# A change to a kernel

A Trainium2 kernel in raw Bass. Each change is traced through the code before it is run; then its result is given, and at the end why.

## The inputs

From the reference program:

~~~python
D_MODEL = 1024
BATCH = 1
SEQ = 128
DEPTH = 1
DEC_BATCH = 1
DEC_SEQ = 1024
PAST_LEN = 128
GRID_W = 64
MLA_HEADS = 4
MLA_NOPE = 128
MLA_ROPE = 64
MLA_QK = MLA_NOPE + MLA_ROPE
MLA_V = 128
Q_RANK = 512
KV_RANK = 256
ROPE_AXIS = MLA_ROPE // 2
ROPE_BASE = 10000.0
Q_BLOCK = 128
RET_HEADS = 4
RET_DK = 128
RET_DV = 128
RET_CHUNK = 128
IN_SIZES = (Q_RANK, KV_RANK, MLA_ROPE, RET_HEADS * RET_DK, RET_HEADS * RET_DK, RET_HEADS * RET_DV, RET_HEADS * RET_DV)
IN_DIM = Q_RANK + KV_RANK + MLA_ROPE + 2 * RET_HEADS * RET_DK + 2 * RET_HEADS * RET_DV
MIX_DIM = MLA_HEADS * MLA_V + RET_HEADS * RET_DV
PEER_HEADS = 8
PEER_QDIM = 256
PEER_HALF = PEER_QDIM // 2
N_KEYS = 128
N_EXPERTS = N_KEYS * N_KEYS
PEER_TOPK = 16
PEER_BLOCK = 128
EPS = 1e-6
kernel_name = "hybrid_mla_retention_peer_diffusion_step"
~~~

The reference program's inputs, by name, type and shape:

~~~text
x_prompt: float32 [1, 128, 1024]
x_sample: float32 [1, 1024, 1024]
c: float32 [1, 1024]
cache_ckv: float32 [1, 1, 128, 256]
cache_krope: float32 [1, 1, 128, 64]
state_ret: float32 [1, 1, 2, 4, 128, 128]
c_ctx: float32 [1024]
w_ada: float32 [1, 1024, 6144]
b_ada: float32 [1, 6144]
norm1_w: float32 [1, 1024]
w_in: float32 [1, 1024, 2880]
q_norm_w: float32 [1, 512]
w_uq: float32 [1, 512, 768]
kv_norm_w: float32 [1, 256]
w_ukv: float32 [1, 256, 1024]
q_head_norm_w: float32 [1, 192]
k_head_norm_w: float32 [1, 192]
ret_decay_logit: float32 [1, 2, 4]
ret_gn_w: float32 [1, 512]
w_out: float32 [1, 1024, 1024]
norm2_w: float32 [1, 1024]
w_pq: float32 [1, 1024, 2048]
sub_keys1: float32 [1, 128, 128]
sub_keys2: float32 [1, 128, 128]
u_table: float32 [1, 16384, 1024]
v_table: float32 [1, 16384, 1024]
~~~

## The kernel

This version passes the check below. Parts that the changes do not touch are left out, as marked.

~~~python
import numpy as np
import concourse.bass as bass
from concourse import mybir
from contextlib import ExitStack
F32 = mybir.dt.float32
F32R = mybir.dt.float32r
U16 = mybir.dt.uint16
U32 = mybir.dt.uint32
BF16 = mybir.dt.bfloat16
ALU = mybir.AluOpType
ACT = mybir.ActivationFunctionType
AX = mybir.AxisListType
P = 128
D = 1024
KD = D // P
TILES = 9
CTX = TILES
T = TILES * P
HEADS = 4
# ... lines 20 to 31 left out
N_KEYS = 128
N_EXPERTS = N_KEYS * N_KEYS
GROUP = 3
SPARSE = 3
DENSE_AT = SPARSE * P
# ... lines 37 to 42 stand in the diff
    j, i = np.meshgrid(np.arange(P), np.arange(P), indexing="ij")
    k_scale = np.float32(P ** -0.5)
    grid = np.zeros((P, 2, P), np.float32)
# ... lines 46 to 74 left out
        self.eng, self.sem, self.base, self.n = eng, sem, 0, 0
# ... lines 76 to 81 left out
def tiles_in_two_stages(eng, pre, post):
# ... lines 83 to 85 left out
    with eng.Fori(0, 3) as k:
# ... lines 87 to 93 left out
def use_of(t, slot):
    if isinstance(t, int):
        return t // 2
    return (t - slot) // 2
class Mem:
    def __init__(self, nc, stack):
        self.nc, self.stack = nc, stack
    def sb(self, name, shape, dt=F32):
        return self.stack.enter_context(self.nc.sbuf_tensor(name, shape, dt))
    def ps(self, name, shape, dt=F32):
        return self.stack.enter_context(self.nc.psum_tensor(name, shape, dt))
def stage_modulation(nc, sem, m, keep, a):
# ... lines 106 to 122 left out
        sem(x) for x in ("sig_done", "cond_ready", "row_full", "row_free", "rows_done"))
    cols_full, gate_full, gate_free = sem("cols_full"), sem("gate_full"), sem("gate_free")
    dve_a, act_a, lg_ready, ln_in, ln_out, rel_done = (
        sem(x) for x in ("dve_a", "act_a", "lg_ready", "ln_in", "ln_out", "rel_done"))
# ... lines 127 to 129 left out
    with nc.Block() as block:
        @block.sync
        def _(sp):
            sp.dma_start(cT[:], a["cT"]).then_inc(small_in, 16)
            sp.dma_start(sel[:], a["sel"]).then_inc(small_in, 16)
            sp.dma_start(nw[:], a["norm_cols"]).then_inc(small_in, 16)
            sp.dma_start(logit[:], a["decay_logit"].partition_broadcast(P)).then_inc(small_in, 16)
            sp.dma_start(keep.grid[:], a["grid"]).then_inc(const_in, 16)
            sp.dma_start(keep.cols[:], a["cols"]).then_inc(const_in, 16)
            with sp.Fori(0, CHUNKS // 2) as k:
                for s in range(2):
                    sp.wait_ge(row_full, k * 2 + s + 1)
                    sp.dma_start(wada[s][:], wv[:, :, bass.ds(k * 1024 + s * 512, 512)]).then_inc(ada_in[s], 16)
                    sp.wait_ge(row_free, k * 2 + s + 1)
                    sp.dma_start(brow[s][:], a["b_ada"][bass.ds(k * 1024 + s * 512, 512)].partition_broadcast(2)).then_inc(bias_in[s], 16)
            for q in range(2):
                sp.dma_start(keep.w_raw[q][:], w_in_v[:, 2 * q:2 * q + 2, 0:CHUNK]).then_inc(keep.w_in_in[q], 16)
        @block.tensor
        def _(pe):
            pe.sem_inc(row_full, 2)
# ... lines 150 to 177 left out
        def _(dve):
            link = Links(dve, dve_a)
            dve.sem_inc(row_free, 2)
# ... lines 181 to 197 left out
            link(nc.vector.tensor_scalar(keep.dec[:, 2:4, :], keep.dec[:, 2:4, :], float(P ** -0.5), None, ALU.mult))
            with dve.Fori(0, CHUNKS // 2) as k:
                for s in range(2):
# ... lines 201 to 205 left out
                    dve.sem_inc(row_free, 1)
            dve.wait_ge(cols_full, 1)
            pc = pcol[:].rearrange("p (n k c) -> p n k c", n=4, k=KD)
            for i in range(2):
                for cond in range(2):
                    nc.vector.scalar_tensor_tensor(out=keep.mod[:, 2 * i, cond, :], in0=pc[:, 2 * i, :, cond], scalar=1.0,
                                                   in1=nw[:, i, :], op0=ALU.add, op1=ALU.mult)
# ... lines 213 to 218 left out
        def _(act):
            act.wait_ge(small_in, 64)
            nc.scalar.activation(sig[:], cT[:], ACT.Sigmoid).then_inc(sig_done, 1)
            nc.scalar.activation(dk[:, 0, :], logit[:], ACT.Abs).then_inc(act_a, 1)
            act.wait_ge(act_a, 1)
            nc.scalar.activation(dk[:, 0, :], dk[:, 0, :], ACT.Exp, scale=-1.0).then_inc(ln_in, 1)
            act.wait_ge(ln_out, 1)
            nc.scalar.activation(dk[:, 4, :], dk[:, 1, :], ACT.Ln).then_inc(act_a, 1)
            act.wait_ge(lg_ready, 1)
            act.wait_ge(const_in, 32)
            for n, (dirn, col) in enumerate(((0, 0), (1, 1), (0, 2), (1, 3))):
                nc.scalar.activation(keep.dec[:, n, :], keep.log_decay[:, dirn * 4:dirn * 4 + 4], ACT.Exp, scale=keep.cols[:, col:col + 1])
            nc.scalar.activation(keep.cdec[:], keep.log_decay[:], ACT.Exp, scale=keep.cols[:, 5:6]).then_inc(rel_done, 1)
def stage_project(nc, sem, m, keep, a):
    CHUNKS, PARTS = IN_DIM // CHUNK, 4
    KP = KD // PARTS
# ... lines 235 to 241 left out
    pT = [m.ps(f"pT{i}", [P, KD, P]) for i in range(2)]
    pz = [m.ps(f"pz{i}", [P, 512]) for i in range(3)]
    raws = [xt[0][:].rearrange("p (k c) -> p k c", k=KD), xt[1][:].rearrange("p (k c) -> p k c", k=KD),
            xn[:].rearrange("p (k c) -> p k c", k=KD), hT[:]]
    flat = keep.pairsT[:].rearrange("p r t -> p (r t)")
# ... lines 247 to 253 stand in the diff
    whi_full, w_full, z_full, z_read, ctx_in, waited = (
        sem(x) for x in ("whi_full", "w_full", "z_full", "z_read", "ctx_in", "split_waited"))
    xv = a["x"].rearrange("(t p) d -> t p d", p=P)
    w_in_v = a["w_in"].rearrange("(k p) n -> p k n", p=P)
    w_hi, w_lo = keep.w_hi, keep.w_lo
    u_rows = keep.u_rows.rearrange("(j i) d -> j i d", i=P)
    def chunks(eng, body):
        body(0, 0)
        with eng.Fori(0, (CHUNKS - 1) // 2) as k:
            body(k * 2 + 1, 1)
            body(k * 2 + 2, 0)
    with nc.Block() as block:
        @block.sync
        def _(sp):
            for t in range(2):
                sp.dma_start(xt[t][:], xv[t]).then_inc(x_in[t], 16)
            sp.dma_start(keep.z1[:, CTX, Q_RANK:Q_RANK + KV_RANK], a["cache_ckv"]).then_inc(ctx_in, 16)
            sp.dma_start(keep.z1[:, CTX, Q_RANK + KV_RANK:Z_ATT], a["cache_krope"]).then_inc(ctx_in, 16)
            def load(c, q):
# ... lines 273 to 283 stand in the diff
                load(1, q)
            sp.wait_ge(h_full, TILES)
            with sp.Fori(1, CHUNKS - 1) as c:
                for t in range(TILES - 1):
                    load_keys(c, t)
                    if t % 2:
                        load(c + 1, t // 2)
# ... lines 291 to 298 stand in the diff
        def _(pool):
            def split(c, s):
                if not (isinstance(c, int) and c == 0):
                    pool.wait_ge(z_full, c * TILES)
                for q in range(PARTS):
                    part, raw = slice(q * KP, (q + 1) * KP), keep.w_raw[q % 2]
                    pool.wait_ge(keep.w_in_in[q % 2], c * (PARTS // 2 * 16) + (q // 2 * 16 + 16))
                    pool.sem_inc(waited, 1)
                    nc.gpsimd.tensor_copy(w_hi[s][:, part, :], raw[:]).then_inc(whi_full, 1)
                    pool.wait_ge(whi_full, c * PARTS + q + 1)
                    nc.gpsimd.tensor_sub(w_lo[s][:, part, :], raw[:], w_hi[s][:, part, :].bitcast(F32)).then_inc(w_full, 1)
            chunks(pool, split)
        @block.scalar
        def _(act):
            act.sem_inc(z_read, 3)
# ... lines 314 to 319 left out
            def modulated(t):
# ... lines 321 to 325 left out
                for k in range(KD):
                    last = nc.scalar.activation(hT[:, k, :], pT[t % 2][:, k, :], ACT.Identity, scale=keep.mod[:, 0, c, k:k + 1],
                                                bias=keep.mod[:, 1, c, k:k + 1])
                last.then_inc(mod_full, 1)
            def evict(c, t):
                act.wait_ge(z_full, (c + 1) * TILES + t + 1)
                bank = pz[t % 3]
                if isinstance(c, int) and c < 2:
                    nc.scalar.activation(keep.z1[:, t, c * CHUNK:(c + 1) * CHUNK], bank[:, 0:CHUNK], ACT.Copy).then_inc(z_read, 1)
                    return
                if isinstance(c, int):
                    nc.scalar.activation(keep.z1[:, t, 2 * CHUNK:Z_ATT], bank[:, 0:CHUNK - CUT], ACT.Copy)
                    wait_count(act, z_out[t % 3], t // 3 * 16)
                    nc.scalar.activation(zs[t % 3][:, 0:CUT], bank[:, CHUNK - CUT:CHUNK], ACT.Copy).then_inc(z_read, 1)
# ... lines 340 to 342 left out
                act.wait_ge(z_out[t % 3], c * 48 + (t // 3 * 16 - 96))
                nc.scalar.activation(zs[t % 3][:], bank[:, 0:CHUNK], ACT.Copy).then_inc(z_read, 1)
# ... lines 345 to 354 stand in the diff
                    squares(t + 1)
                modulated(t)
# ... lines 357 to 366 left out
            with act.Fori(3, CHUNKS) as c:
                late_chunk(c)
        @block.vector
        def _(dve):
            def normalised(t):
# ... lines 372 to 376 left out
                nc.vector.tensor_scalar(xn[:], xt[s][:], st[s][:, 2:3], None, ALU.mult).then_inc(xn_full, 1)
            normalised(0)
            for t in range(TILES):
                if t + 1 < TILES:
                    normalised(t + 1)
                dve.wait_ge(mod_full, t + 1)
# ... lines 383 to 396 stand in the diff
        @block.tensor
        def _(pe):
            pe.sem_inc(z_full, TILES)
            pe.sem_inc(turned, 4)
            def transposed(t):
                pe.wait_ge(xn_full, t + 1)
                wait_count(pe, mod_full, t - 1)
                for k in range(KD):
                    last = nc.tensor.transpose(pT[t % 2][:, k, :], xn[:, k * P:(k + 1) * P], keep.ident)
                last.then_inc(T_full, 1)
            def multiply(c, s, t):
                pe.wait_ge(z_read, c * TILES + t + 1)
                for k in range(KD):
                    for n, (h, w) in enumerate(((h_hi, w_hi), (h_hi, w_lo), (h_lo, w_hi))):
# ... lines 411 to 424 stand in the diff
                    transposed(0)
                pe.wait_ge(w_full, c * PARTS + PARTS)
# ... lines 427 to 435 left out
def stage_qkv(nc, sem, m, keep, a):
# ... lines 437 to 458 left out
    pcq = m.ps("pcq", [P, 4, P])
    pckv = m.ps("pckv", [P, 512])
    pq = m.ps("pq", [P, 2, 512])
    pkv = m.ps("pkv", [P, 2, 512])
    pf = [m.ps(f"pf{i}", [P, 4, P]) for i in range(2)]
    w_in, z_sq, z_rms, z_rec, ckvn_full = (sem(x) for x in ("qkv_w_in", "z_sq", "z_rms", "z_rec", "ckvn_full"))
    zT_full, cqT_full, ckvT_full, qkv_full, v_kept, qk_kept = (
        sem(x) for x in ("zT_full", "cqT_full", "ckvT_full", "qkv_full", "v_kept", "qk_kept"))
# ... lines 467 to 470 left out
    def is_ctx(t):
        return isinstance(t, int) and t == CTX
    with nc.Block() as block:
        def all_tiles(eng, pre, heads, project, post):
# ... lines 475 to 482 left out
            with eng.Fori(0, 3) as k:
# ... lines 484 to 492 left out
        nothing = lambda t, s: None
        @block.gpsimd
        def _(pool):
            def copy(t):
                if not (isinstance(t, int) and t == 0):
                    pool.wait_ge(zT_full, t)
                nc.gpsimd.tensor_copy(cq[:], keep.z1[:, t, 0:Q_RANK]).then_inc(cq_full, 1)
            copy(0)
            with pool.Fori(1, TILES) as t:
                copy(t)
        @block.sync
        def _(sp):
            sp.dma_start(w_uq[:], a["w_uq"].rearrange("(k p) n -> p k n", p=P)).then_inc(w_in, 16)
            sp.dma_start(w_ukv[:], a["w_ukv"].rearrange("(k p) n -> p k n", p=P)).then_inc(w_in, 16)
            sp.dma_start(qncol[:], a["q_norm_cols"]).then_inc(w_in, 16)
            sp.dma_start(kvn[:], a["kv_norm"].partition_broadcast(P)).then_inc(w_in, 16)
            sp.dma_start(wqh[:], a["q_head_norm"].partition_broadcast(P)).then_inc(w_in, 16)
            sp.dma_start(wkh[:], a["k_head_norm"].partition_broadcast(P)).then_inc(w_in, 16)
            sp.dma_start(rope[:], a["rope"]).then_inc(w_in, 16)
            sp.dma_start(a["out"][3][0, 0], keep.z1[:, 0, Q_RANK + KV_RANK:Z_ATT]).then_inc(cache_out, 16)
            sp.wait_ge(ckvn_full, 1)
            sp.dma_start(a["out"][2][0, 0], ckvn[:]).then_inc(cache_out, 16)
            sp.wait_ge(cache_out, 32)
        @block.scalar
        def _(act):
# ... lines 518 to 532 left out
            def project(t, s):
                act.wait_ge(qkv_full, t + 1)
                nc.scalar.activation(keep.v_sb[:, t].rearrange("p (b h v) -> p b h v", b=2, h=2),
                                     pkv[:].rearrange("p b (h c) -> p b h c", h=2)[:, :, :, P:2 * P], ACT.Copy).then_inc(v_kept, 1)
# ... lines 537 to 549 left out
            def post(t, s):
                if not is_ctx(t):
                    act.wait_ge(f0_full, t + 1)
                    nc.scalar.activation(keep.qTn[:, :, bass.ds(t * P, P)], pf[0][:], ACT.Copy).then_inc(f0_read, 1)
# ... lines 554 to 556 left out
                nc.scalar.activation(keep.kTr[:, :, bass.ds(t * P, P)], pf[0][:, 2:4, :], ACT.Copy).then_inc(f2_read, 1)
            all_tiles(act, pre, heads, project, post)
        @block.vector
        def _(dve):
            link = Links(dve, dve_c)
            dve.wait_ge(w_in, 112)
            def pre(t, s):
                z = keep.z1[:, t]
                if not is_ctx(t):
# ... lines 566 to 572 left out
                    nc.vector.scalar_tensor_tensor(out=ckvn[:], in0=z[:, Q_RANK:Q_RANK + KV_RANK], scalar=st[s][:, 6:7],
                                                   in1=kvn[:], op0=ALU.mult, op1=ALU.mult).then_inc(ckvn_full, 1)
# ... lines 575 to 590 left out
            def heads(t, s):
# ... lines 592 to 612 left out
                else:
                    for h in range(HEADS):
                        last = nc.vector.scalar_tensor_tensor(out=qn[:, h, :], in0=qs[:, h, :], scalar=hst[:, 2, h:h + 1],
                                                              in1=wqh[:], op0=ALU.mult, op1=ALU.mult)
# ... lines 617 to 626 left out
        def _(pe):
            pe.wait_ge(w_in, 112)
            def pre(t, s):
                if not is_ctx(t):
                    pe.wait_ge(ckvn_full, t + 1)
                if not (isinstance(t, int) and t == 0):
# ... lines 633 to 636 left out
                else:
                    pe.wait_ge(cq_full, t + 1)
                    for k in range(4):
                        nc.tensor.transpose(pcq[:, k, :], cq[:, k * P:(k + 1) * P], keep.ident)
                for k in range(2):
                    src = z[:, Q_RANK + k * P:Q_RANK + (k + 1) * P] if is_ctx(t) else ckvn[:, k * P:(k + 1) * P]
                    last = nc.tensor.transpose(pckv[:, k * P:(k + 1) * P], src, keep.ident)
# ... lines 644 to 656 left out
            def post(t, s):
                pe.wait_ge(qk_ready, t + 1)
                if not (isinstance(t, int) and t == 0):
                    pe.wait_ge(f2_read, t)
                    pe.wait_ge(f1_read, t)
                if not is_ctx(t):
                    for h in range(HEADS):
                        last = nc.tensor.transpose(pf[0][:, h, :], qn[:, h, 0:NOPE], keep.ident)
                    last.then_inc(f0_full, 1)
                for h in range(HEADS):
                    last = nc.tensor.transpose(pf[1][:, h, :], kn[:, h, :], keep.ident)
                last.then_inc(f1_full, 1)
                if not is_ctx(t):
                    pe.wait_ge(f0_read, t + 1)
                    for b in range(2):
                        nc.tensor.transpose(pf[0][:, b, :], qr[:, 2 * b:2 * b + 2, :].rearrange("p h c -> p (h c)"), keep.ident)
                for b in range(2):
                    last = nc.tensor.transpose(pf[0][:, 2 + b, :], kr[:, 2 * b:2 * b + 2, :].rearrange("p h c -> p (h c)"), keep.ident)
                last.then_inc(f2_full, 1)
            all_tiles(pe, pre, nothing, project, post)
def stage_attention(nc, sem, m, keep, a):
    KT = TILES
    qcn = m.sb("qcn", [P, HEADS, P])
    qcr = m.sb("qcr", [P, 2, P])
    probs = [m.sb(f"probs{i}", [P, KT * P]) for i in range(2)]
    pT_sb = m.sb("pT_sb", [P, KT, P])
# ... lines 683 to 689 stand in the diff
                         "o_full", "rec_done", "o_read"))
    def spans(t):
# ... lines 692 to 698 stand in the diff
                for h in range(HEADS):
                    if not (isinstance(t, int) and t == 0):
                        pool.wait_ge(s_full, (t - 1) * HEADS + h + 1)
                    if h % 2 == 0:
                        if not (isinstance(t, int) and t == 0):
                            pool.wait_ge(s_full, (t - 1) * HEADS + h + 2)
                        nc.gpsimd.tensor_copy(qcr[:, h // 2, :], keep.qTr[:, h // 2, bass.ds(t * P, P)])
                    nc.gpsimd.tensor_copy(qcn[:, h, :], keep.qTn[:, h, bass.ds(t * P, P)]).then_inc(q_full, 1)
            copy(0)
            copy(1)
            with pool.Fori(2, TILES) as t:
                copy(t)
        @block.tensor
        def _(pe):
            def scores(t, h):
                n = t * HEADS + h
                cuts, _, k0 = spans(t)
                pe.wait_ge(q_full, n + 1)
                if not (isinstance(n, int) and n == 0):
                    pe.wait_ge(s_read, n)
                r = slice((h % 2) * ROPE, (h % 2 + 1) * ROPE)
                for lo, hi in cuts:
# ... lines 721 to 745 stand in the diff
                        scores(t, h + 1)
# ... lines 747 to 752 stand in the diff
                tile(t)
            tile(TILES - 1, more=False)
        @block.scalar
        def _(act):
            def exps(t, h):
# ... lines 758 to 760 left out
                nc.scalar.activation(probs[h % 2][:, 0:kts * P], ps_s[:, 0:kts * P], ACT.Exp, scale=SCALE, bias=sst[h % 2][:, 1:2],
                                     accum_out=sst[h % 2][:, 2:3]).then_inc(p_full, 1)
                act.wait_ge(p_full, n + 1)
                act.sem_inc(s_read, 1)
            def evict(t, h):
                n = t * HEADS + h
                _, kts, _ = spans(t)
                act.wait_ge(t_full, n + 1)
                if kts > 4:
# ... lines 770 to 782 stand in the diff
                tile(t)
            tile(TILES - 1, more=False)
        @block.vector
        def _(dve):
            def maxima(t, h):
                n = t * HEADS + h
                _, kts, _ = spans(t)
                dve.wait_ge(s_full, n + 1)
# ... lines 791 to 807 stand in the diff
                        maxima(t, h + 1)
                    elif more:
                        maxima(t + 1, 0)
                    evict(t, h)
            maxima(0, 0)
            tile(0)
            with dve.Fori(1, TILES - 1) as t:
                tile(t)
            tile(TILES - 1, more=False)
def wait_count(eng, sem, count):
    if not isinstance(count, int) or count > 0:
        eng.wait_ge(sem, count)
def stage_retention(nc, sem, m, keep, a):
# ... lines 821 to 843 left out
    bank_q, bank_k, bank_qf, bank_qb, bank_a, bank_s = (
        m.ps(f"bank_{x}", [P, HEADS, P]) for x in ("q", "k", "qf", "qb", "a", "s"))
    bank_o = [m.ps(f"bank_o{i}", [P, HEADS, P]) for i in range(2)]
# ... lines 847 to 849 left out
        sem(x) for x in ("qf_full", "qb_full", "kf_full", "ret_qT", "ret_kT", "ret_qfT", "ret_qbT"))
    t1_full, t2_full, a_full, aT_full, o_full, st_full, sf_next, sig_full, sg_full = (
        sem(x) for x in ("ret_t1", "ret_t2", "ret_a", "ret_aT", "ret_o", "ret_st", "sf_next", "gate_sig", "gate_silu"))
    decays_full, waited = sem("decays_full"), sem("aggr_waited")
    var_full, std_full, mix_done, dve_d, fin_full, st_out = (
        sem(x) for x in ("ret_var", "ret_std", "ret_mix", "ret_dve", "fin_full", "st_out"))
    zd = keep.z_dram
    LINKS = 3
    with nc.Block() as block:
        @block.sync
        def _(sp):
            sp.dma_start(s_b[:, TILES - 1, :], a["state"][:, 1].rearrange("p h v -> p (h v)")).then_inc(s_in, 16)
            sp.dma_start(s_f[:], a["state"][:, 0].rearrange("p h v -> p (h v)")).then_inc(s_in, 16)
            sp.dma_start(gn[:], a["gn"].partition_broadcast(P)).then_inc(g_in, 16)
            sp.dma_start(chunk[:], a["chunk"]).then_inc(s_in, 16)
            for n in range(TILES - 2):
                if n >= 2:
                    sp.wait_ge(sb_upd, n - 1)
                sp.dma_start(kv[n % 2][:].rearrange("p a c -> p (a c)"), zd[TILES - 1 - n][:, HV:3 * HV]).then_inc(kv_in[n % 2], 16)
            def load(t, s):
                if not (isinstance(t, int) and t < 2):
                    sp.wait_ge(st_full, t - 1)
                    sp.wait_ge(sb_upd, TILES - 1)
                    sp.wait_ge(sg_full, t * 2 - 2)
                sp.dma_start(zt[s][:].rearrange("p a h c -> p (a h c)"), zd[t]).then_inc(z_in[s], 16)
            tiles_in_two_stages(sp, load, lambda t, s: None)
            sp.dma_start(keep.w_out[:], a["w_out"].rearrange("(k p) n -> p k n", p=P)).then_inc(keep.w_out_in, 16)
            sp.wait_ge(fin_full, 2)
            for d in range(2):
                sp.dma_start(a["out"][4][0, 0, d].rearrange("h k v -> k h v"), s_fin[:, d].rearrange("p (h v) -> p h v", h=HEADS)).then_inc(st_out, 16)
            sp.wait_ge(st_out, 32)
# ... lines 881 to 969 left out
        def _(act):
            act.wait_ge(s_in, 48)
            for n in range(8):
                last = nc.scalar.activation(decays[:, n, :], chunk[:, C_RELF + n // 4, :], ACT.Exp, scale=keep.log_decay[:, n:n + 1])
            last.then_inc(decays_full, 1)
            def pre(t, s):
                act.wait_ge(z_in[s], use_of(t, s) * 16 + 16)
                wait_count(act, mix_done, t)
                nc.scalar.activation(sg[s][:], zt[s][:, 3].rearrange("p h c -> p (h c)"), ACT.Sigmoid).then_inc(sig_full, 1)
                act.wait_ge(t1_full, t + 1)
                wait_count(act, a_full, t)
                nc.scalar.activation(qT[:], bank_q[:], ACT.Copy).then_inc(qT_full, 1)
                act.wait_ge(t2_full, t + 1)
                wait_count(act, o_full, t - 1)
                nc.scalar.activation(qfT[s][:], bank_qf[:], ACT.Copy).then_inc(qfT_full, 1)
            def post(t, s):
                act.wait_ge(var_full, t + 1)
                nc.scalar.activation(rs[:, 0, :], mv[:, :, 1], ACT.Sqrt, bias=keep.cols[:, 4:5]).then_inc(std_full, 1)
            tiles_in_two_stages(act, pre, post)
        @block.vector
        def _(dve):
            link = Links(dve, dve_d)
            dve.sem_inc(mix_done, 1)
            dve.sem_inc(sf_next, 1)
# ... lines 994 to 1021 left out
            def post(t, s):
# ... lines 1023 to 1027 left out
                dve.sem_inc(waited, 1)
# ... lines 1029 to 1049 left out
                nc.vector.tensor_mul(keep.mix[:, t, HV:2 * HV], on[:].rearrange("p h c -> p (h c)"), sg[s][:]).then_inc(mix_done, 1)
# ... lines 1051 to 1053 left out
def stage_scores(nc, sem, m, keep, a):
# ... lines 1055 to 1078 left out
    pT = m.ps("pT2", [P, KD, P])
# ... lines 1080 to 1092 left out
        sem(x) for x in ("mx_full", "mt_full", "mT_full", "po_full", "xt2_in", "x1_full", "x1_out", "ss2", "rms2", "rec2", "xn2_full"))
    ht_full, hs_full, h2_out, psc_full, sc_full, dve_t, e_in, e_out, pairs_full, pt_full, pairs_read, gated, idxf_full, step_full, hot_full, picked = (
        sem(x) for x in ("ht_full", "hs_full", "h2_out", "psc_full", "sc_full", "topk_dve", "e_in", "e_out",
                         "pairs_full", "pairsT_full", "pairs_read", "gated", "idxf_full", "step_full", "hot_full", "picked"))
# ... lines 1097 to 1100 left out
    with nc.Block() as block:
        @block.sync
        def _(sp):
# ... lines 1104 to 1108 left out
            def tile(t):
                if not (isinstance(t, int) and t == 0):
                    sp.wait_ge(x1_out, t * 16)
                    sp.wait_ge(xn_full, t)
                    sp.sem_inc(waited, 1)
# ... lines 1114 to 1137 left out
        def _(pool):
            pool.sem_inc(picked, 2)
            nc.gpsimd.tensor_copy(iota16[:], keep.grid[:, C_IOTA, 0:TOPK])
            nc.gpsimd.tensor_copy(starts[:], keep.cols[:, 6:6 + TOPK]).then_inc(e_in, 1)
            def mix_rows(t):
                wait_count(pool, mt_full, t)
                nc.gpsimd.tensor_copy(mx[:], keep.mix[:, t, :]).then_inc(mx_full, 1)
# ... lines 1145 to 1169 left out
        def _(pe):
            pe.sem_inc(pt_full, 1)
# ... lines 1172 to 1187 left out
            def transpose_h(t):
                pe.wait_ge(xn_full, t + 1)
                pe.wait_ge(mT_full, min(t + 2, TILES) if isinstance(t, int) else t + 2)
# ... lines 1191 to 1201 left out
            def pairs_to_columns(t):
                pe.wait_ge(pairs_full, t + 1)
                pe.wait_ge(mT_full, min(t + 4, TILES) if isinstance(t, int) else t + 4)
# ... lines 1205 to 1235 left out
        def _(act):
            def mix_columns(t):
                act.wait_ge(mt_full, t + 1)
                wait_count(act, po_full, t)
                nc.scalar.activation(mT[:], pT[:], ACT.Copy).then_inc(mT_full, 1)
            def norm(t):
# ... lines 1242 to 1246 left out
                nc.scalar.activation(xn[:], x1[:], ACT.Copy, scale=st[:, 2:3]).then_inc(xn_full, 1)
# ... lines 1248 to 1255 left out
            def keep_scores(t):
                act.wait_ge(psc_full, t + 1)
                wait_count(act, e_in, t + 1)
                nc.scalar.activation(sc[:], psc[:], ACT.Copy).then_inc(sc_full, 1)
# ... lines 1260 to 1262 left out
            def before():
# ... lines 1264 to 1266 left out
                for n in range(0, 2 * G, 2):
                    act.wait_ge(wc_full, n + 1)
                    nc.scalar.activation(wc[:, (n % 2) * 4:(n % 2) * 4 + 4, n // 2, :], psc[:, 4 * (n % 4):4 * (n % 4) + 4, :], ACT.Copy).then_inc(wc_read_a, 1)
# ... lines 1270 to 1282 left out
        def _(dve):
            link = Links(dve, dve_t)
            dve.sem_inc(pairs_read, 1)
# ... lines 1286 to 1293 left out
            def first_sort(t):
                dve.wait_ge(sc_full, t + 1)
                dve.sem_inc(waited, 1)
# ... lines 1297 to 1299 left out
            def second_sort(t):
# ... lines 1301 to 1307 left out
                dve.sem_inc(waited, 1)
                sixteen_best(cand, cand2, best, sel, PEER_HEADS)
            def weights(t):
# ... lines 1311 to 1328 left out
                nc.vector.tensor_tensor(pairs[:, 2], pairs[:, 2], sums[:, 1, :].unsqueeze(2).to_broadcast([P, PEER_HEADS, TOPK]), ALU.mult).then_inc(pairs_full, 1)
                dve.wait_ge(pt_full, t + 2)
                nc.vector.tensor_copy(keep.pairsT[:, :, bass.ds(t * P, P)], pT[:, 0:3, :]).then_inc(pairs_read, 1)
            def sixteen_best(x, rest, values, where, groups):
# ... lines 1333 to 1335 left out
                dve.sem_inc(waited, 1)
# ... lines 1337 to 1341 left out
                dve.sem_inc(waited, 1)
# ... lines 1343 to 1345 left out
                dve.sem_inc(waited, 1)
# ... lines 1347 to 1370 left out
class WeightSteps:
# ... lines 1372 to 1376 left out
        self.nc, self.keep, self.banks, self.base = nc, keep, banks, base
# ... lines 1378 to 1390 left out
        nc, keep = self.nc, self.keep
# ... lines 1392 to 1408 left out
    def scalar(self, act, n, s):
# ... lines 1410 to 1412 left out
        self.nc.scalar.activation(out.rearrange("p j b -> p b j"), self.pw[s % self.banks][:], ACT.Copy).then_inc(self.pw_read, 1)
    def store(self, eng, block):
        wait_count(eng, self.stored, block * 16)
        eng.sem_inc(self.wt_free, 1)
        eng.wait_ge(self.pw_read, block * self.PER_BLOCK + (self.PER_BLOCK + self.banks))
        eng.dma_start(self.keep.w_dram[block + self.base // BLOCK], self.wt[:, block % 2]).then_inc(self.stored, 16)
def stage_weights(nc, sem, m, keep, a):
# ... lines 1420 to 1427 left out
    part_done, idx_full, idx_done, rows_full, rows_read = (
        sem(x) for x in ("part_done", "idx_full", "idx_done", "h_rows_full", "h_rows_read"))
# ... lines 1430 to 1435 left out
    with nc.Block() as block:
        @block.vector
        def _(dve):
            def link(ins, n):
                ins.then_inc(part_done, 1)
                dve.wait_ge(part_done, n)
            w.keys(dve)
            shares = keep.pairsT[:, 2, DENSE_AT:T]
            nc.vector.tensor_copy(keep.index, keep.pairsT[:, 0:2, DENSE_AT:T])
            link(nc.vector.tensor_copy(keep.parts[:, 0, :], shares), 1)
            link(nc.vector.tensor_sub(rest[:], shares, keep.parts[:, 0, :]), 2)
            link(nc.vector.tensor_copy(keep.parts[:, 1, :], rest[:]), 3)
            link(nc.vector.tensor_sub(rest[:], rest[:], keep.parts[:, 1, :]), 4)
            link(nc.vector.tensor_copy(keep.parts[:, 2, :], rest[:]), 5)
            dve.wait_ge(idx_full, 1)
            tiles = lambda r: p_idx[:, r, 0:DENSE_AT].rearrange("p (s k) -> p s k", s=SPARSE)
            nc.vector.tensor_copy(keep.shares, tiles(2))
            nc.vector.tensor_copy(keep.dots, tiles(0)).then_inc(idx_done, 1)
            dve.wait_ge(idx_done, 1)
            nc.vector.scalar_tensor_tensor(out=keep.experts.bitcast(U32), in0=tiles(1), scalar=float(N_KEYS), in1=keep.dots,
                                           op0=ALU.mult, op1=ALU.add).then_inc(idx_done, 1)
            steps(dve, lambda n, s: w.vector(dve, n, s))
        @block.tensor
        def _(pe):
            pe.sem_inc(w.pw_full, 2)
            for r in range(3):
                for s in range(SPARSE):
                    last = nc.tensor.transpose(p_idx[:, r, s * P:(s + 1) * P], keep.pairsT[:, r, s * P:(s + 1) * P], keep.ident)
            last.then_inc(idx_full, 1)
            for s in range(SPARSE):
                pe.wait_ge(h_in[s], 16)
                wait_count(pe, rows_read, s)
                for k in range(KD):
                    last = nc.tensor.transpose(p_h[:, k, :], hs[s][:, k, :], keep.ident)
                last.then_inc(rows_full, 1)
            steps(pe, lambda n, s: w.tensor(pe, n, s))
        @block.scalar
        def _(act):
            act.sem_inc(w.wt_free, 1)
            act.sem_inc(w.pw_read, w.banks)
            for s in range(SPARSE):
                act.wait_ge(rows_full, s + 1)
                nc.scalar.activation(keep.h_rows[:, s, :], p_h[:].rearrange("p k c -> p (k c)"), ACT.Copy).then_inc(rows_read, 1)
            steps(act, lambda n, s: w.scalar(act, n, s))
        @block.sync
        def _(sp):
            for s in range(SPARSE):
                sp.dma_start(hs[s][:], keep.h2_dram[:, :, s * P:(s + 1) * P]).then_inc(h_in[s], 16)
            w.store(sp, 0)
            with sp.Fori(1, BLOCKS) as b:
                w.store(sp, b)
            sp.wait_ge(w.stored, 16 * BLOCKS)
def stage_experts(nc, sem, m, keep, a):
# ... lines 1489 to 1491 left out
    SLOTS = 2
# ... lines 1493 to 1500 left out
    w = WeightSteps(nc, sem, m, keep, 1, "next", GT, keep.pairsT[:, 2, DENSE_AT:DENSE_AT + N_KEYS * WeightSteps.B // 2].bitcast(BF16))
# ... lines 1502 to 1504 left out
    rows = [[m.sb(f"rows{s}{i}", [P, D]) for i in range(SLOTS)] for s in range(SPARSE)]
# ... lines 1506 to 1509 left out
    h_in, u_in, v_in, w_in = sem("h_in"), pair("u_in"), pair("v_in"), sem("w_load")
    rows_in = [[sem(f"rows_in{s}{i}") for i in range(SLOTS)] for s in range(SPARSE)]
    rows_used, rows_gelu, sums_done, xs_in, sparse_mul, sparse_full, sparse_out = (
        sem(x) for x in ("rows_used", "rows_gelu", "sums_done", "xs_in", "sparse_mul", "sparse_full", "sparse_out"))
    x1_in, y_out = [sem(f"x1_in{i}") for i in range(GROUP)], [sem(f"y_out{i}") for i in range(GROUP)]
    h_hi_full, h_lo_full, uhi_full, ulo_full, vhi_full, vlo_full, a_full, gelu_full, g_full, ghi_full, glo_full, y_step, y_mul, y_full = (
        sem(x) for x in ("h_hi_full", "h_lo_full", "uhi_full", "ulo_full", "vhi_full", "vlo_full", "a_full", "gelu_full",
                         "g_full", "ghi_full", "glo_full", "y_step", "y_mul", "y_full"))
# ... lines 1518 to 1520 left out
        both = lambda n, j, s: (pre(n, j, s), late(n, j, s) if late else None)
# ... lines 1522 to 1554 left out
    with nc.Block() as block:
        @block.sync
        def _(sp):
            def load(n, j, s):
                wait_count(sp, ulo_full, n - 1)
                sp.dma_start(u_raw[s][:], a["uT"][j]).then_inc(u_in[s], 16)
                wait_count(sp, vlo_full, n - 1)
                sp.dma_start(v_raw[s][:], a["v"][j]).then_inc(v_in[s], 16)
# ... lines 1563 to 1586 left out
        def _(act):
            act.sem_inc(w.wt_free, 1)
            act.sem_inc(w.pw_read, w.banks)
            def split(n, j, s):
                act.wait_ge(u_in[s], used(n, s) * 16 + 16)
                wait_count(act, a_full, n - 1)
                nc.scalar.activation(u_hi[s][:], u_raw[s][:], ACT.Copy).then_inc(uhi_full, 1)
            def split_v(n, j, s):
                act.wait_ge(v_in[s], used(n, s) * 16 + 16)
                wait_count(act, y_step, n)
                nc.scalar.activation(v_hi[s][:], v_raw[s][:], ACT.Copy).then_inc(vhi_full, 1)
# ... lines 1598 to 1608 left out
        def _(pool):
# ... lines 1610 to 1619 left out
            def gather(n):
                g, j = divmod(n, J)
                for s in range(SPARSE):
                    wait_count(pool, rows_used, (n - SLOTS) * SPARSE + s + 1)
                    at = bass.IndirectOffsetOnAxis(ap=keep.experts[:, s, j:j + 1].bitcast(U32), axis=0)
                    pool.indirect_dma_start(rows[s][n % SLOTS][:], None, (keep.u_rows, v_rows)[g], at).then_inc(rows_in[s][n % SLOTS], 16)
# ... lines 1626 to 1647 left out
        def _(dve):
            dve.sem_inc(g_full, 1)
# ... lines 1650 to 1663 left out
            def dots(j):
                for s in range(SPARSE):
                    slot = rows[s][j % SLOTS]
                    dve.wait_ge(rows_in[s][j % SLOTS], 16 * (j // SLOTS + 1))
                    nc.vector.tensor_tensor_reduce(out=slot[:], in0=slot[:], in1=keep.h_rows[:, s, :], op0=ALU.mult, op1=ALU.add,
                                                   scale=1.0, scalar=0.0, accum_out=keep.dots[:, s, j:j + 1]).then_inc(rows_used, 1)
            def sums(j):
                n = j + J
                for s in range(SPARSE):
                    slot, total, share = rows[s][n % SLOTS], keep.h_rows[:, s, :], keep.shares[:, s, j:j + 1]
                    dve.wait_ge(rows_in[s][n % SLOTS], 16 * (n // SLOTS + 1))
                    if j == 0:
                        nc.vector.tensor_scalar(total, slot[:], share, None, ALU.mult).then_inc(rows_used, 1)
                    else:
                        dve.wait_ge(rows_used, (n - 1) * SPARSE + s + 1)
                        nc.vector.scalar_tensor_tensor(out=total, in0=slot[:], scalar=share, in1=total, op0=ALU.mult, op1=ALU.add).then_inc(rows_used, 1)
# ... lines 1680 to 1707 left out
        def _(pe):
            pe.sem_inc(w.pw_full, 2)
            pe.sem_inc(y_step, 1)
            for g in range(GROUPS):
# ... lines 1712 to 1721 left out
                def up(n, j, s):
# ... lines 1723 to 1727 left out
                    for hi in (True, False):
                        if not hi:
                            pe.wait_ge(glo_full, n + 1)
                        for i in range(GROUP):
                            part = (g_hi if hi else g_lo)[s][:, i * P:(i + 1) * P]
# ... lines 1733 to 1741 left out
def build(nc, a, debug=None):
    with ExitStack() as stack:
        top = Mem(nc, stack)
        keep = Keep()
        def run(stage):
            taken = []
            def sem(name):
                taken.append(nc.alloc_semaphore(name=name))
                return taken[-1]
# ... lines 1751 to 1754 left out
        keep.grid = top.sb("grid", [P, 2, P])
        keep.ident = keep.grid[:, C_IDENT, :]
        keep.cols = top.sb("cols", [P, 6 + TOPK])
        keep.mod = top.sb("mod", [P, 4, 2, KD])
        keep.gate = top.sb("gate", [P, 2, 2, D])
        spare = keep.gate[:, 0].rearrange("p c d -> p (c d)").bitcast(BF16)
        keep.index = spare[:, 0:2 * DENSE].rearrange("p (r t) -> p r t", r=2)
        keep.parts = spare[:, 2 * DENSE:5 * DENSE].rearrange("p (r t) -> p r t", r=3)
        keep.dec = top.sb("dec", [P, 4, HEADS])
        keep.cdec = top.sb("cdec", [P, 8])
        keep.log_decay = top.sb("log_decay", [P, 8])
        keep.pairsT = top.sb("pairsT", [P, 3, T])
        keep.experts, keep.dots, keep.shares = (keep.pairsT[:, r, 0:DENSE_AT].rearrange("p (s k) -> p s k", s=SPARSE) for r in range(3))
        keep.z_dram = nc.dram_tensor("z_spill", [TILES, P, Z_RET], F32).ap()
        keep.x1_dram = nc.dram_tensor("x1_spill", [TILES, P, D], F32).ap()
        keep.h2_dram = nc.dram_tensor("h2_spill", [P, KD, T], F32).ap()
        keep.w_dram = nc.dram_tensor("weights_spill", [DENSE // BLOCK, P, N_KEYS, BLOCK], F32).ap()
        keep.u_rows = nc.dram_tensor("u_rows", [N_EXPERTS, D], F32).ap()
        keep.w_in_in = [stack.enter_context(nc.semaphore(f"w_in_in{c}")) for c in range(2)]
        keep.w_out_in = stack.enter_context(nc.semaphore("w_out_in"))
        with ExitStack() as s1:
            m1 = Mem(nc, s1)
            keep.mix = m1.sb("mix", [P, TILES, D])
# ... lines 1778 to 1792 left out
                keep.v_sb = m2.sb("v_sb", [P, TILES + 1, HEADS * P])
# ... lines 1794 to 1804 left out
        keep.h_rows = top.sb("h_rows", [P, SPARSE, D])
# ... lines 1806 to 1842 left out
~~~

## The check

Each version is built for the chip and then run in the instruction-level simulator with its race detector on. The run must end, and the outputs must be finite and agree with the reference within bounds. A version can fail by a data race, a semaphore race, a deadlock, NaN or inf, wrong values, a read of memory that it has not written, or a refusal by the build. The simulator fills memory that was never written with NaN and refuses most reads of bytes that still belong to an earlier tile.

## Change 1, to the kernel above

~~~diff
--- before.py
+++ after.py
@@ -37,6 +37,7 @@
 DENSE = T - DENSE_AT
 BLOCK = 16
 NEG = -3.0e38
+EARLY_ROWS = 64
 C_IDENT, C_IOTA = range(2)
 C_RELF, C_RELB, C_MASKF, C_MASKB = range(4)
 def grid_constants():
@@ -247,7 +248,7 @@
     rows = [flat[:, i * D:(i + 1) * D] for i in range(2)]
     u_in, row_out = [sem(f"rows_u_in{i}") for i in range(4)], [sem(f"row_out{i}") for i in range(2)]
     turned, rows_read = sem("rows_turned"), sem("rows_read")
-    PAIR, SHARE = 2, 2 * (TILES - 1)
+    SHARE, SLOTS = TILES - 1, 2
     x_in, z_out = [sem(f"x_in{i}") for i in range(2)], [sem(f"z_out{i}") for i in range(3)]
     ss_done, rms_done, rstd_done, xn_full, T_full, mod_full, hi_full, h_full = (
         sem(x) for x in ("ss_done", "rms_done", "rstd_done", "xn_full", "T_full", "mod_full", "proj_hi_full", "h_full"))
@@ -273,11 +274,9 @@
                 sp.wait_ge(w_full, c * PARTS + q - 1)
                 sp.dma_start(keep.w_raw[q % 2][:], w_in_v[:, q * KP:(q + 1) * KP, bass.ds(c * CHUNK, CHUNK)]).then_inc(keep.w_in_in[q % 2], 16)
             def load_keys(c, t):
-                for n in range(PAIR):
-                    m = (c - 1) * SHARE + (t * PAIR + n)
-                    slot = t % 2 * PAIR + n
-                    sp.wait_ge(turned, m + 1)
-                    sp.dma_start(raws[slot], a["uT"][m]).then_inc(u_in[slot], 16)
+                m = (c - 1) * SHARE + t
+                sp.wait_ge(turned, m + 1)
+                sp.dma_start(raws[t % 4], a["uT"][m]).then_inc(u_in[t % 4], 16)
             for q in range(2, PARTS):
                 load(0, q)
             for q in range(PARTS):
@@ -291,8 +290,8 @@
             for t in range(TILES - 1):
                 load_keys(CHUNKS - 1, t)
             sp.wait_ge(ctx_in, 32)
-            for i in range(PAIR):
-                sp.wait_ge(row_out[i], 16 * N_KEYS // PAIR)
+            for i in range(SLOTS):
+                sp.wait_ge(row_out[i], 16 * EARLY_ROWS // SLOTS)
             for i in range(3):
                 sp.wait_ge(z_out[i], 16 * 3 * (CHUNKS - 2))
         @block.gpsimd
@@ -345,10 +344,9 @@
                 act.wait_ge(z_read, c * TILES + t + 4)
                 act.dma_start(keep.z_dram[t][:, bass.ds(c * CHUNK - Z_ATT, CHUNK)], zs[t % 3][:]).then_inc(z_out[t % 3], 16)
             def store_rows(c, t):
-                for n in range(PAIR):
-                    m = (c - 1) * SHARE + (t * PAIR + n)
-                    act.wait_ge(rows_read, m + 3)
-                    act.dma_start(u_rows[m], rows[n]).then_inc(row_out[n], 16)
+                m = (c - 1) * SHARE + t
+                act.wait_ge(rows_read, m + 3)
+                act.dma_start(u_rows[m], rows[t % SLOTS]).then_inc(row_out[t % SLOTS], 16)
             squares(0)
             for t in range(TILES):
                 if t + 1 < TILES:
@@ -383,14 +381,13 @@
                 nc.vector.tensor_copy(h_hi[t][:], hT[:]).then_inc(hi_full, 1)
                 dve.wait_ge(hi_full, t + 1)
                 nc.vector.tensor_sub(h_lo[t][:], hT[:], h_hi[t][:].bitcast(F32)).then_inc(h_full, 1)
-            dve.sem_inc(rows_read, PAIR)
+            dve.sem_inc(rows_read, SLOTS)
             def read_rows(c):
                 for t in range(TILES - 1):
-                    for n in range(PAIR):
-                        m = (c - 1) * SHARE + (t * PAIR + n)
-                        dve.wait_ge(turned, m + 5)
-                        wait_count(dve, row_out[n], ((c - 1) * (TILES - 1) + t) * 16)
-                        nc.vector.tensor_copy(rows[n], pT[n][:].rearrange("p k c -> p (k c)")).then_inc(rows_read, 1)
+                    m, n = (c - 1) * SHARE + t, t % SLOTS
+                    dve.wait_ge(turned, m + 5)
+                    wait_count(dve, row_out[n], ((c - 1) * (SHARE // SLOTS) + t // SLOTS) * 16)
+                    nc.vector.tensor_copy(rows[n], pT[n][:].rearrange("p k c -> p (k c)")).then_inc(rows_read, 1)
             read_rows(1)
             with dve.Fori(2, CHUNKS) as c:
                 read_rows(c)
@@ -411,14 +408,12 @@
                         last = nc.tensor.matmul(pz[t % 3][:, 0:CHUNK], h[t][:, k, :], w[s][:, k, :], start=k == n == 0, stop=k == KD - 1 and n == 2)
                 last.then_inc(z_full, 1)
             def turn_rows(c, t):
-                for n in range(PAIR):
-                    m = (c - 1) * SHARE + (t * PAIR + n)
-                    slot = t % 2 * PAIR + n
-                    pe.wait_ge(u_in[slot], ((c - 1) * 4 + (t // 2 + 1)) * 16)
-                    pe.wait_ge(rows_read, m + 1)
-                    for k in range(KD):
-                        last = nc.tensor.transpose(pT[n][:, k, :], raws[slot][:, k, :], keep.ident)
-                    last.then_inc(turned, 1)
+                m = (c - 1) * SHARE + t
+                pe.wait_ge(u_in[t % 4], ((c - 1) * (SHARE // 4) + (t // 4 + 1)) * 16)
+                pe.wait_ge(rows_read, m + 1)
+                for k in range(KD):
+                    last = nc.tensor.transpose(pT[t % SLOTS][:, k, :], raws[t % 4][:, k, :], keep.ident)
+                last.then_inc(turned, 1)
             def chunk(c, s):
                 first = isinstance(c, int)
                 if first:
@@ -683,7 +678,14 @@
     sst = [m.sb(f"sst{i}", [P, 4]) for i in range(2)]
     ps_s = m.ps("ps_s", [P, 3 * 512])
     ps_t = m.ps("ps_t", [P, 12, P])
-    ps_o = m.ps("ps_o", [P, P])
+    ps_o = ps_t[:, 11, :]
+    raws = [m.sb(f"key_cols{i}", [P, KD, P]) for i in range(4)]
+    rows = [m.sb(f"key_rows{i}", [P, KD, P]) for i in range(2)]
+    pU = m.ps("pU", [P, KD, P])
+    HALF = KD // 2
+    u_in, row_out = [sem(f"keys_in{i}") for i in range(4)], [sem(f"keys_out{i}") for i in range(2)]
+    turned_a, turned_d, rows_a, rows_d = sem("keys_turned_act"), sem("keys_turned_dve"), sem("keys_rows_act"), sem("keys_rows_dve")
+    u_rows = keep.u_rows.rearrange("(j i) d -> j i d", i=P)
     SCALE = QK ** -0.5
     q_full, s_full, s_read, max_done, bias_done, p_full, t_full, pt_a, pt_d, o_full, rec_done, o_read = (
         sem(x) for x in ("q_full", "s_full", "s_read", "max_done", "bias_done", "p_full", "pt_full", "pt_act", "pt_dve",
@@ -692,7 +694,38 @@
         if isinstance(t, int) and t == 0:
             return [(0, P)], 1, 0
         return [(0, 512), (512, 1024), (1024, KT * P)], KT, 1
+    def has_rows(t):
+        return not (isinstance(t, int) and t == 0)
+    def row_block(t, h, x):
+        return (t - 1) * 8 + (2 * h + x)
     with nc.Block() as block:
+        @block.sync
+        def _(sp):
+            def load(t, h, x):
+                b, slot = row_block(t, h, x), h % 2 * 2 + x
+                sp.wait_ge(turned_a, b + 1)
+                sp.dma_start(raws[slot][:], a["uT"][b + EARLY_ROWS]).then_inc(u_in[slot], 16)
+            def store(t, h, x):
+                b = row_block(t, h, x)
+                sp.wait_ge(rows_a, b + 1)
+                sp.wait_ge(rows_d, b + 1)
+                sp.dma_start(u_rows[b + EARLY_ROWS], rows[x][:].rearrange("p k c -> p (k c)")).then_inc(row_out[x], 16)
+            def four(t, part, stores=True):
+                for h in (part * 2, part * 2 + 1):
+                    for x in range(2):
+                        load(t, h, x)
+                        if stores:
+                            store(t - 1 + part, 2 - part * 2 + h % 2, x)
+            four(1, 0, stores=False)
+            four(1, 1)
+            with sp.Fori(2, TILES) as t:
+                four(t, 0)
+                four(t, 1)
+            for h in (2, 3):
+                for x in range(2):
+                    store(TILES - 1, h, x)
+            for x in range(2):
+                sp.wait_ge(row_out[x], 16 * (N_KEYS - EARLY_ROWS) // 2)
         @block.gpsimd
         def _(pool):
             def copy(t):
@@ -721,25 +754,38 @@
                     nc.tensor.matmul(ps_s[:, lo:hi], qcn[:, h, :], keep.kTn[:, h, k0 * P + lo:k0 * P + hi], start=True, stop=False)
                     last = nc.tensor.matmul(ps_s[:, lo:hi], qcr[r, h // 2, :], keep.kTr[r, h // 2, k0 * P + lo:k0 * P + hi], start=False, stop=True)
                 last.then_inc(s_full, 1)
+            def turn_half(t, h, x, q):
+                if not has_rows(t):
+                    return
+                b, slot = row_block(t, h, x), h % 2 * 2 + x
+                if q == 0:
+                    pe.wait_ge(u_in[slot], ((t - 1) * 2 + (h // 2 + 1)) * 16)
+                wait_count(pe, (rows_d, rows_a)[q], b)
+                for k in range(q * HALF, (q + 1) * HALF):
+                    last = nc.tensor.transpose(pU[:, k, :], raws[slot][:, k, :], keep.ident)
+                last.then_inc((turned_d, turned_a)[q], 1)
             def values(t, h):
                 n = t * HEADS + h
                 _, kts, k0 = spans(t)
+                turn_half(t, h, 0, 0)
                 pe.wait_ge(p_full, n + 1)
                 if not (isinstance(n, int) and n == 0):
                     pe.wait_ge(pt_a, n)
                     pe.wait_ge(pt_d, n)
+                    pe.wait_ge(o_read, n)
                 for k in range(kts):
                     last = nc.tensor.transpose(ps_t[:, k, :], probs[h % 2][:, k * P:(k + 1) * P], keep.ident)
                 last.then_inc(t_full, 1)
+                turn_half(t, h, 0, 1)
+                turn_half(t, h, 1, 0)
                 pe.wait_ge(pt_a, n + 1)
-                if not (isinstance(n, int) and n == 0):
-                    pe.wait_ge(o_read, n)
                 order = [*range(4, kts), *range(min(4, kts))]
                 for k in order:
                     if k == 0:
                         pe.wait_ge(pt_d, n + 1)
-                    last = nc.tensor.matmul(ps_o[:], pT_sb[:, k, :], keep.v_sb[:, k0 + k, h * P:(h + 1) * P], start=k == order[0], stop=k == order[-1])
+                    last = nc.tensor.matmul(ps_o, pT_sb[:, k, :], keep.v_sb[:, k0 + k, h * P:(h + 1) * P], start=k == order[0], stop=k == order[-1])
                 last.then_inc(o_full, 1)
+                turn_half(t, h, 1, 1)
             def tile(t, more=True):
                 for h in range(HEADS):
                     if h < HEADS - 1:
@@ -747,6 +793,7 @@
                     elif more:
                         scores(t + 1, 0)
                     values(t, h)
+            pe.sem_inc(turned_a, 4)
             scores(0, 0)
             tile(0)
             with pe.Fori(1, TILES - 1) as t:
@@ -770,13 +817,21 @@
                     nc.scalar.activation(pT_sb[:, 4:kts, :], ps_t[:, 4:kts, :], ACT.Copy).then_inc(pt_a, 1)
                 else:
                     act.sem_inc(pt_a, 1)
+            def keep_rows(t, h, x):
+                if has_rows(t):
+                    b = row_block(t, h, x)
+                    act.wait_ge(turned_a, b + 5)
+                    wait_count(act, row_out[x], ((t - 1) * HEADS + h) * 16)
+                    nc.scalar.activation(rows[x][:, HALF:KD, :], pU[:, HALF:KD, :], ACT.Copy).then_inc(rows_a, 1)
             def tile(t, more=True):
                 for h in range(HEADS):
                     evict(t, h)
+                    keep_rows(t, h, 0)
                     if h < HEADS - 1:
                         exps(t, h + 1)
                     elif more:
                         exps(t + 1, 0)
+                    keep_rows(t, h, 1)
             exps(0, 0)
             tile(0)
             with act.Fori(1, TILES - 1) as t:
@@ -791,17 +846,25 @@
                 nc.vector.reduce_max(sst[h % 2][:, 0:1], ps_s[:, 0:kts * P], AX.X).then_inc(max_done, 1)
                 dve.wait_ge(max_done, n + 1)
                 nc.vector.tensor_scalar(sst[h % 2][:, 1:2], sst[h % 2][:, 0:1], -SCALE, None, ALU.mult).then_inc(bias_done, 1)
+            def keep_rows(t, h, x):
+                if has_rows(t):
+                    b = row_block(t, h, x)
+                    dve.wait_ge(turned_d, b + 1)
+                    wait_count(dve, row_out[x], ((t - 1) * HEADS + h) * 16)
+                    nc.vector.tensor_copy(rows[x][:, 0:HALF, :], pU[:, 0:HALF, :]).then_inc(rows_d, 1)
             def evict(t, h):
                 n = t * HEADS + h
                 _, kts, _ = spans(t)
+                keep_rows(t, h, 0)
                 dve.wait_ge(t_full, n + 1)
                 if not (isinstance(n, int) and n == 0):
                     dve.wait_ge(o_full, n)
                 nc.vector.tensor_copy(pT_sb[:, 0:min(4, kts), :], ps_t[:, 0:min(4, kts), :]).then_inc(pt_d, 1)
                 nc.vector.reciprocal(sst[h % 2][:, 3:4], sst[h % 2][:, 2:3]).then_inc(rec_done, 1)
+                keep_rows(t, h, 1)
                 dve.wait_ge(rec_done, n + 1)
                 dve.wait_ge(o_full, n + 1)
-                nc.vector.tensor_scalar(keep.mix[:, t, h * P:(h + 1) * P], ps_o[:], sst[h % 2][:, 3:4], None, ALU.mult).then_inc(o_read, 1)
+                nc.vector.tensor_scalar(keep.mix[:, t, h * P:(h + 1) * P], ps_o, sst[h % 2][:, 3:4], None, ALU.mult).then_inc(o_read, 1)
             def tile(t, more=True):
                 for h in range(HEADS):
                     if h < HEADS - 1:
~~~

### Trace

1. Hunks in order.
- Constant `EARLY_ROWS = 64`.
- Projection constants: `SHARE, SLOTS = TILES - 1, 2` replaces `PAIR`.
- Projection `load_keys`, final waits, `store_rows`, `read_rows`, `turn_rows`: one key block per tile step instead of two; `raws[t % 4]`, `rows[t % 2]`, `pT[t % 2]`, semaphores `turned`, `u_in`, `rows_read`, `row_out`.
- Attention declarations: `ps_o` becomes `ps_t[:, 11, :]`; new SBUF `raws` (4) and `rows` (2), new PSUM `pU`, eight semaphores.
- A new sync block, with `load`, `store`, `four`.
- PE `turn_half`, a moved `o_read` wait, `pe.sem_inc(turned_a, 4)`.
- ACT and DVE `keep_rows`, and the changed `evict`.

2. Projection indices. `late_chunk` runs to CHUNKS - 1 and the old code covered 128 blocks with 16 per chunk, so CHUNKS - 1 = 8. Now `m = (c - 1) * 8 + t` runs 0..63, which matches `EARLY_ROWS`. Since 8 is a multiple of 4 and of 2, `t % 4` equals m % 4 and `t % 2` equals m % 2.

3. Projection counts. A load of m waits `turned` m + 1; the initial 4 makes that "block m - 4 turned", the slot's last user. Each slot of `u_in` receives two loads per chunk: for c=1, t=0 the wait is 16; for c=1, t=4 it is 32; for c=8, t=7 it is (14 + 2) * 16 = 256, the sixteenth load. PE waits `rows_read` m + 1 with an initial 2, so block m - 2 has left `pT[t % 2]`. DVE waits `turned` m + 5. Its `row_out` wait is (c-1)*4 + t//2 stores: 0 for t=0,1, one for t=2, 31 for c=8, t=7, exactly the earlier stores of that slot. The end wait is 16 * 64 // 2 = 512 = 32 stores. These agree.

4. Does the first use of the aliased buffers still follow their old owner? `raws` alias `xt`, `xn`, `hT`; `sp.wait_ge(h_full, TILES)` stands before the key loads. The first `turn_rows` needs `u_in`, hence `h_full`, hence all reads of `pT` by `modulated`. The loader may now run four steps ahead where it had two, so its waits are no tighter. The call sites of `turn_rows` and `store_rows` are left out, but they keep their names and arguments.

5. Attention PSUM space. `ps_s` is 6144 bytes, `ps_t` 12 * 512 = 6144, `pU` 8 * 512 = 4096: 16384 bytes, eight banks, each tensor on a bank boundary. The projection stage's `pT` and `pz` and the qkv stage's list also reach eight banks, so no persistent PSUM is in the way.

6. Does `ps_o` in slot 11 harm slots 8..11's bank? A full tile uses `ps_t` slots 0..8, so slot 8 shares a bank with `ps_o`. The Trainium skill's PSUM page says a start matmul clears written bits for the whole bank, not data. The `ps_o` group starts after `pe.wait_ge(pt_a, n + 1)`, when ACT has read slots 4..8. No transpose into that bank lies inside the group; `turn_half` calls stand before and after it and write `pU`. The next transpose into slot 8 comes after `pe.wait_ge(o_read, n)`, so DVE has taken `ps_o`.

7. Could two engines collide in that bank? DVE reads `ps_o` after `o_full`; ACT's read of slots 4..8 for the next n needs `t_full`, which is behind `o_read`. DVE's `ps_t[:, 0:4]` is another bank. For t=0, only slot 0 is used and the matmul waits `pt_d`. No collision.

8. `pU` banks. Slots 0..3 are one bank, read only by DVE; 4..7 the next, read only by ACT. PE writes the first half after `rows_d >= b`, the second after `rows_a >= b`: the previous block's read is complete in each. For b=0 the wait is 0. Each half is drained on its own semaphore: DVE at `turned_d` b + 1, ACT at `turned_a` b + 5 with the initial 4.

9. `raws` in attention. `b = (t-1)*8 + 2h + x`, slot = b % 4. A load waits `turned_a` b + 1, that is block b - 4 with its second half turned; the first half precedes it, and the tensor-engine page says matmuls complete in program order. `u_in` wait: t=1, h=0 gives 16; h=2 gives 32; t=8, h=3 gives 256, the sixteenth. A slot's next load is issued after the wait for the former one has passed, so no two increments overlap.

10. `rows` in attention. Both halves wait ((t-1)*4+h)*16 on `row_out[x]`: t=1,h=0 none; t=1,h=1 one; t=8,h=3 31. One store per (t,h,x) precedes. The store waits both `rows_a` and `rows_d` b + 1. The end wait is 512 = 32 stores per buffer.

11. Sync order by hand. Loads 0..3; then load 4, store 0, load 5, store 1, load 6, store 2, load 7, store 3. Part 0 of t=2: load 8, store (1,2,0) = 4, up to store 7. The tail stores 60..63. So the stream is always load b, store b - 4. Destinations `b + EARLY_ROWS` run 64..127, disjoint from the projection's. Loads reach block 127, inside `uT`.

12. Can PE stall for ever? In `values(n)`, the first `turn_half` needs DVE's `keep_rows(h-1, 1)`. That stands after `pt_d` of n - 1 and needs `turned_d` from PE, issued before its value matmuls. It also needs the store of (h-2,1); ACT copies that after `exps` of h-1, already needed for `p_full`. It closes.

13. The middle of `values(n)`. `turn_half(x=0,q=1)` needs ACT's (h-1,1), which ACT does after `exps(n)` and before `evict(n)`; its source was the last thing in `values(n-1)`. `turn_half(x=1,q=0)` needs DVE's (h,0), placed at the top of `evict` ahead of `t_full`. DVE reaches it after `maxima(n+1)`, whose scores PE issues before `values(n)`. `turn_half(x=1,q=1)` needs ACT's (h,0), which follows `evict(n)` and needs only x=0's second half. No cycle.

14. ACT and sync. ACT's (h,0) waits the store of (h-1,0), which stands behind load (h+1,0), needing block (h-1,0) turned, done. `exps(n+1)` needs `bias_done` from `maxima(n+1)`, before DVE's `evict(n)`. The last tile ends with (8,3,1) on PE, ACT and DVE, then stores 60..63 release sync. Closed.

15. The moved `rec_done` wait still precedes the scaled output. The reciprocal reads the accumulated sum after `t_full`, hence after `p_full`. Operands: fp32 transposes into PSUM, ACT and DVE copies from PSUM to SBUF, DMAs between DRAM and SBUF, all allowed; every `raws` byte is loaded before its transpose.

16. SBUF grows by 4 * 4096 + 2 * 4096 = 24576 bytes. Printed top buffers are about 31.7 KB, `mix` 36864, `v_sb` 20480, attention's own about 17 KB. The query and key buffers are declared on left-out lines; full-width ones would add about 58 KB, for about 189 KB in all against roughly 208 KiB. Whether `z1` still holds separate space cannot be read.

17. Weighing. No count, bank or order failed. The riskiest access is `ps_o` inside the transposes' bank, closed by `pe.wait_ge(o_read, n)` before the transposes and `pt_a` n + 1 before the group. What remains is the unseen SBUF total. The forecast is a pass.

Verdict before the run: it passes the check (chance of passing: 85 in 100).

### Result

The version passed the check.

## Why change 1 passed

A near version failed with a data race:

~~~text
PsumBankConflict: PSUM bank conflict (core 0): PE WRITE(ps_t) and the earlier DVE READ(ps_t) both use PSUM bank 5, partitions 0-31, and nothing orders them: the earlier instruction is DVE instruction #440 and engine PE is only synchronized with DVE instructions through #438.
[cut]
~~~

From that version to this one:

~~~diff
--- before.py
+++ after.py
@@ -773,4 +773,5 @@
                     pe.wait_ge(pt_a, n)
                     pe.wait_ge(pt_d, n)
+                    pe.wait_ge(o_read, n)
                 for k in range(kts):
                     last = nc.tensor.transpose(ps_t[:, k, :], probs[h % 2][:, k * P:(k + 1) * P], keep.ident)
@@ -779,6 +780,4 @@
                 turn_half(t, h, 1, 0)
                 pe.wait_ge(pt_a, n + 1)
-                if not (isinstance(n, int) and n == 0):
-                    pe.wait_ge(o_read, n)
                 order = [*range(4, kts), *range(min(4, kts))]
                 for k in order:
~~~

`ps_o` is now `ps_t[:, 11, :]`. With `ps_s` in banks 0 to 2, slots 8 to 11 of `ps_t` form bank 5, so slot 8's transposes for item n share a bank with `ps_o` of item n - 1.

The line that keeps it right is `pe.wait_ge(o_read, n)`, placed ahead of the transposes. `o_read` is incremented by DVE's `tensor_scalar` from `ps_o`, so that read has ended before PE writes the bank. The waits on `pt_a` and `pt_d` cover only the evictions of slots 4..8 and 0..3.

The near version had this wait after the transposes. Its message names a PE write and an earlier DVE read of `ps_t` in bank 5, with PE synchronised through #438 and the read being #440. That is likely a slot 8 transpose against the `ps_o` read. Before the change the late wait sufficed, because `ps_o` was a separate PSUM tensor.

Within item n, the group starts only after `pe.wait_ge(pt_a, n + 1)`, so ACT has left slots 4..8. The deciding rule, one engine per bank and quadrant at a time, comes from the PSUM page of the Trainium skill and from the message. By that page the near version's overlap would be an error on the chip; not run there.

The trace in hindsight. The forecast was right. Step 6 decided it, by placing `o_read` before the transposes into slot 8's bank.

Step 1 is false in "eight semaphores": four `keys_in`, two `keys_out` and four turned and rows semaphores make ten.

Step 5 is false: "the projection stage's pT and pz ... also reach eight banks". Two `pT` of two banks and three `pz` of one make seven; only the qkv list makes eight.

Step 13 is false: ACT's (h,0) "needs only x=0's second half". It also waits on `row_out[0]`, which step 14 then supplies.

Step 15 calls the `rec_done` wait moved; the diff leaves that line in place and puts `keep_rows(t, h, 1)` ahead of it.

Step 16 rested on left-out query and key buffers, with 58 KB as a guess; the pass settles that the SBUF total fits. Step 4 left the call sites of `turn_rows` and `store_rows` unseen; the pass settles those for the check.

To carry over. When a PSUM accumulator is moved into a bank that another instruction group also writes, check that the wait for its reader stands before the first write to any slot of that bank, not merely before the accumulator's own next group.
